# A change to a kernel

A Trainium2 kernel in Tile. Each change is traced through the code before it is run; then its result is given, and at the end why.

## The inputs

From the reference program:

~~~python
D_MODEL = 1024
BATCH = 1
SEQ = 1024
DEPTH = 2
PLE_DIM = 256
N_EVEN = (DEPTH + 1) // 2
N_ODD = DEPTH // 2
A_WIDTH = D_MODEL // 2
A_GROUPS = 4
A_GROUP_DIM = A_WIDTH // A_GROUPS
A_CHUNK = 128
B_HEADS = 4
B_HEAD_DIM = (D_MODEL // 2) // B_HEADS
B_WIDTH = B_HEADS * B_HEAD_DIM
B_CONV = 4
B_CHUNK = 64
C_HEADS = 8
C_HEAD_DIM = D_MODEL // (2 * C_HEADS)
C_VALUE_DIM = 2 * C_HEAD_DIM
Q_BLOCK = 128
D_FF = 4 * D_MODEL
EVEN_IN = 2 * A_WIDTH + 4 * B_WIDTH + 2 * B_HEADS
NORM_EPS = 1e-6
RES_SCALE = 0.5
kernel_name = 'hybrid_gmlp_gdn_diffattn_trunk'
_drawn_inputs = setup_inputs
def setup_inputs(seed: int = 0) -> dict:
    key = jax.random.key(seed)
    ks = jax.random.split(key, 32)
    f32 = jnp.float32
    def normal(k, shape, scale):
        return jax.random.normal(k, shape, f32) * scale
    def gain(k, shape):
        return 1.0 + 0.1 * jax.random.normal(k, shape, f32)
    dt = jnp.exp(jax.random.uniform(ks[9], (N_EVEN, B_HEADS), f32,
                                    minval=math.log(1e-3), maxval=math.log(1e-1)))
    return {
        'x': normal(ks[0], (BATCH, SEQ, D_MODEL), 1.0),
        'p': normal(ks[1], (DEPTH, BATCH, SEQ, PLE_DIM), 1.0),
        'ln_mix_e': gain(ks[2], (N_EVEN, D_MODEL)),
        'w_in_e': normal(ks[3], (N_EVEN, D_MODEL, EVEN_IN), D_MODEL ** -0.5),
        'gmlp_v_gain': gain(ks[4], (N_EVEN, A_WIDTH)),
        'gmlp_ws': normal(ks[5], (N_EVEN, A_GROUPS, A_CHUNK, A_CHUNK), A_CHUNK ** -0.5),
        'gmlp_bs': gain(ks[6], (N_EVEN, A_GROUPS, A_CHUNK)),
        'gdn_conv': normal(ks[7], (N_EVEN, B_CONV, 3 * B_WIDTH), B_CONV ** -0.5),
        'gdn_a_log': jnp.log(jax.random.uniform(ks[8], (N_EVEN, B_HEADS), f32, minval=1.0, maxval=16.0)),
        'gdn_dt_bias': dt + jnp.log(-jnp.expm1(-dt)),
        'gdn_out_gain': gain(ks[10], (N_EVEN, B_HEAD_DIM)),
        'w_out_e': normal(ks[11], (N_EVEN, A_WIDTH + B_WIDTH, D_MODEL), (A_WIDTH + B_WIDTH) ** -0.5 * RES_SCALE),
        'ln_mix_o': gain(ks[12], (N_ODD, D_MODEL)),
        'w_qkv_o': normal(ks[13], (N_ODD, D_MODEL, 3 * C_HEADS * C_VALUE_DIM), D_MODEL ** -0.5),
        'attn_q_gain': gain(ks[14], (N_ODD, C_HEAD_DIM)),
        'attn_k_gain': gain(ks[15], (N_ODD, C_HEAD_DIM)),
        'diff_lambda': normal(ks[16], (N_ODD, 4, C_HEAD_DIM), 0.1),
        'attn_sub_gain': gain(ks[17], (N_ODD, C_VALUE_DIM)),
        'w_out_o': normal(ks[18], (N_ODD, C_HEADS * C_VALUE_DIM, D_MODEL), (C_HEADS * C_VALUE_DIM) ** -0.5 * RES_SCALE),
        'ln_mlp': gain(ks[19], (DEPTH, D_MODEL)),
        'w_mlp1': normal(ks[20], (DEPTH, D_MODEL, D_FF), D_MODEL ** -0.5),
        'w_mlp2': normal(ks[21], (DEPTH, D_FF, D_MODEL), D_FF ** -0.5 * RES_SCALE),
        'ln_ple': gain(ks[22], (DEPTH, D_MODEL)),
        'w_ple_gate': normal(ks[23], (DEPTH, D_MODEL, D_MODEL), D_MODEL ** -0.5),
        'w_ple_proj': normal(ks[24], (DEPTH, PLE_DIM, D_MODEL), PLE_DIM ** -0.5 * RES_SCALE),
    }
def setup_inputs(seed=0):
    import zlib
    import numpy as np
    out = dict(_drawn_inputs(seed))
    spreads = {}
    factors = {'gmlp_v_gain': 3.496,
     'attn_q_gain': 3.067,
     'attn_k_gain': 3.262,
     'ln_ple': 5.002,
     'diff_lambda': 3.143}
    for name, (base, spread) in spreads.items():
        noise = np.random.default_rng([zlib.crc32(name.encode()), seed]).standard_normal(out[name].shape)
        drawn = base * np.exp(spread * noise) if base else spread * noise
        out[name] = __import__('jax').numpy.asarray(drawn.astype(out[name].dtype))
    for name, factor in factors.items():
        out[name] = (out[name] * factor).astype(out[name].dtype)
    return out
~~~

## The kernel

This version passes the check below. Parts that the changes do not touch are left out, as marked.

~~~python
import contextlib
import functools
import itertools
import math
from contextlib import ExitStack
import concourse.bass as bass
import concourse.tile as tile
from concourse import mybir
from concourse.masks import make_identity
F32 = mybir.dt.float32
F32R = mybir.dt.float32r
AF = mybir.ActivationFunctionType
# ... lines 13 to 15 left out
DRAM = bass.MemoryType.DRAM
P = 128
D = 1024
S = 1024
KT = D // P
NT = S // P
HT = 512
EPS = 1e-6
TB = 4
RB = 8
AHEAD = 7
WB = 12
EARLY = 3000
LAG = 3
# ... lines 30 to 35 stand in the diff
IDLE = 6
# ... lines 37 to 43 stand in the diff
    def __init__(self, tc):
        self.tc, self.engine = tc, tc.nc.tensor
        self.fill = False
        self.start(0)
    def start(self, lag):
        self.lag, self.last, self.before = lag, None, [None] * lag
        self.floor = None
    def slot(self):
        self.before.append(self.last)
    def behind(self, inst, mark):
        self.tc.add_manual_dep(inst.ins, mark, mybir.DependencyInfo(mybir.DependencyClass.NoSync, mybir.DependencyReason.DATA), reason="order of issue")
    def _next(self, inst):
        self.mark = inst.ins.name
        if self.floor:
            self.behind(inst, self.floor)
        if not self.lag:
            return
        if not self.fill:
            self.last = inst.ins
        elif self.before[-self.lag] is not None:
            self.behind(inst, self.before[-self.lag].name)
# ... lines 65 to 68 left out
class Weight:
    def __init__(self, T, srcs, nk, m, lo_engine=None, per=2, raws=None):
        self.T, self.srcs, self.nk, self.m, self.per, self.raws = T, srcs, nk, m, per, raws or []
# ... lines 72 to 74 left out
    def split(self, upto=None):
        while len(self.tiles) < min(upto or self.pieces, self.pieces):
            if len(self.raws) == len(self.tiles):
                self.load()
            self.tiles.append(self.T.parts(self.raws[len(self.tiles)], self.lo_engine))
    def load(self):
        ks = slice(len(self.raws) * self.per, min(self.nk, (len(self.raws) + 1) * self.per))
        raw = self.T.raw(ks.stop - ks.start, self.m)
        for ap, c in self.srcs:
            self.T.nc.sync.dma_start(raw[:, :, c : c + ap.shape[1]], ap.rearrange("(k p) m -> p k m", p=P)[:, ks])
        self.raws.append(raw)
    def at(self, k, cols=slice(None)):
        return [x[:, k % self.per, cols] for x in self.tiles[k // self.per]]
class Ready(Weight):
# ... lines 89 to 91 left out
    def split(self, upto=None):
        while len(self.tiles) < min(upto or self.pieces, self.pieces):
            i = len(self.tiles)
            ring = ("w", WB) if i % 2 else ("raw", RB)
            parts = [self.T.wp.tile([P, 2, 256], F32R, tag=ring[0], name=self.T.nm("w"), bufs=ring[1]) for _ in range(2)]
            for j, t in enumerate(parts):
                self.T.nc.sync.dma_start(f32(t), self.dram[i, j])
            self.tiles.append(parts)
# ... lines 100 to 103 left out
class Trunk:
    def __init__(self, tc, ctx):
        self.tc, self.nc = tc, tc.nc
        nc = self.nc
        self.cp = ctx.enter_context(tc.tile_pool(name="const", bufs=1))
        self.wp = ctx.enter_context(tc.tile_pool(name="w", bufs=2))
        self.hp = ctx.enter_context(tc.tile_pool(name="hs", bufs=1))
        ctx.enter_context(tc.tile_pool(name="gap", bufs=1)).tile([P, 8], F32, name="gap")
        self.tp = ctx.enter_context(tc.tile_pool(name="tmp", bufs=TB))
        self.sp = ctx.enter_context(tc.tile_pool(name="small", bufs=2))
        self.rp = ctx.enter_context(tc.tile_pool(name="region", bufs=1))
        self.ps = ctx.enter_context(tc.tile_pool(name="ps", bufs=2, space=PSUM))
        self.wide = ("mm",)
        self.dp = ctx.enter_context(tc.tile_pool(name="dram", bufs=1, space=DRAM))
# ... lines 118 to 129 left out
    def nm(self, s):
        self.n += 1
        return f"{s}_{self.n}"
    def tmp(self, cols=HT):
        t = self.tp.tile([P, HT], F32, tag="t", name=self.nm("t"))
        return t if cols == HT else t[:, :cols]
    def slot(self, tag, shape, dt=F32, name="s"):
        return self.rp.tile(shape, dt, tag=tag, name=self.nm(name))
    def aux(self, shape, tag, name):
        return self.ps.tile(shape, F32, tag=tag, name=self.nm(name))
# ... lines 140 to 144 left out
    def raw(self, n, m):
        return self.wp.tile([P, n, m], F32, tag="raw", name=self.nm("raw"), bufs=RB)
    def parts(self, raw, lo_engine):
        hi, lo = (self.wp.tile(list(raw.shape), F32R, tag="w", name=self.nm("w"), bufs=WB) for _ in range(2))
# ... lines 149 to 155 left out
    def stream(self, projs, first=None):
        def load(j):
            if j < len(projs):
                if projs[j].ready is not None:
                    return Ready(self, projs[j].ready)
                return Weight(self, projs[j].srcs, KT, projs[j].m, projs[j].lo_engine)
# ... lines 162 to 177 left out
    def prepare(self, w_qkv):
        self.qk_dram = [self.dp.tile([4, 2, P, 2, 256], F32, name=self.nm("qk_dram")) for _ in range(8)]
        for hd in range(8):
            for i in range(4):
                raw = self.raw(2, 256)
                for j in range(2):
                    c = j * D + hd * P
                    self.nc.gpsimd.dma_start(raw[:, :, j * P : (j + 1) * P], w_qkv[2 * i * P : 2 * (i + 1) * P, c : c + P].rearrange("(k p) m -> p k m", p=P))
                for j, t in enumerate(self.parts(raw, self.nc.vector)):
                    self.nc.gpsimd.dma_start(self.qk_dram[hd][i, j], f32(t))
                yield
    def prepare_gate(self, wg):
        nc = self.nc
        self.gate_dram = self.dp.tile([7, 4, 2, P, HT], F32, name="gate_dram")
        def put(n, k, src):
            parts = [self.wp.tile([P, 1, HT], F32R, tag="w", name=self.nm("w"), bufs=WB)[:, 0] for _ in range(2)]
            for j, t in enumerate(self.split(src, *parts)):
                nc.gpsimd.dma_start(self.gate_dram[n - 1, k, j], f32(t))
        def get(t, j, l, k):
            nc.gpsimd.dma_start(t, wg[(4 * j + k) * P : (4 * j + k + 1) * P, l * HT : (l + 1) * HT])
        def tt(out, a, b, op=ALU.subtract):
            nc.vector.tensor_tensor(out, a, b, op)
        def fetch(k):
# ... lines 201 to 203 left out
            get(z, 0, 0, k)
# ... lines 205 to 207 left out
        for k in range(4):
            put(4, k, y)
            tt(y, x, y, ALU.add)
            yield
            put(5, k, y)
            tt(x, z, x)
            yield
            put(7, k, x)
            tt(y, y, z)
            get(x, 1, 0, k)
            yield
            put(1, k, z)
            yield
            put(6, k, y)
            yield
            put(2, k, x)
            tt(x, x, y)
            old = x
            if k < 3:
                x, y, z = fetch(k + 1)
# ... lines 228 to 233 stand in the diff
        mm(ps, lhsT=a[0], rhs=b[1], start=False, stop=False)
        mm(ps, lhsT=a[1], rhs=b[0], start=False, stop=last)
    def new_hs(self):
        self.hs_new = [[None] * KT, [None] * KT]
        self.sqs = [None, None]
        self.r, self.rb = [None, None], [None, None]
    def hs_parts(self, half, k):
        return [self.hp.tile([P, HT], F32R, tag=f"{u}{half}{k}", name=self.nm(u)) for u in ("hi", "lo")]
    def split(self, src, hi, lo, lo_engine=None):
        inst = self.nc.scalar.copy(hi, src)
        mark = self.casts.pop(0) if self.casts else None
        if mark:
            self.pe.behind(inst, mark)
        inst = (lo_engine or self.nc.vector).tensor_tensor(lo, src, f32(hi), ALU.subtract)
        if self.first_lo:
            self.pe.behind(inst, self.first_lo)
            self.first_lo = None
        self.split_mark = inst.ins.name
        return hi, lo
    def put_h(self, k, half, h, gain):
        nc = self.nc
        hi, lo = self.hs_parts(half, k)
        self.hi_mark = nc.scalar.activation(hi, h, AF.Copy, scale=gain).ins.name
        nc.vector.scalar_tensor_tensor(lo, h, gain, f32(hi), ALU.mult, ALU.subtract)
        self.hs_new[half][k] = (hi, lo)
    def add_square(self, half, h):
        nc = self.nc
        if self.sqs[half] is None:
            self.sqs[half] = self.sp.tile([P, HT], F32, tag=f"sqs{half}", name=self.nm("sqs"), bufs=1)
            nc.scalar.activation(self.sqs[half], h, AF.Square)
        else:
            sq = self.tmp()
            nc.scalar.activation(sq, h, AF.Square)
            nc.vector.tensor_tensor(self.sqs[half], self.sqs[half], sq, ALU.add)
# ... lines 268 to 270 left out
    def rms(self, half, sqs, ms=None, rows=True, far=False, pt=None):
        nc = self.nc
        if ms is None:
            pt = self.aux_ps() if pt is None else pt
            for t in range(4):
                self.pe.matmul(pt[:, t : t + 1], lhsT=sqs[:, t * P : (t + 1) * P], rhs=self.ones[:, 0:1], start=True, stop=True)
            ms = self.sp.tile([P, 4], F32, tag="ms", name=self.nm("ms"))
            nc.vector.tensor_scalar(ms, pt[:, 0:4], 1.0 / D, EPS, ALU.mult, ALU.add)
        r = self.sp.tile([P, 4], F32, tag=f"r{half}", name=self.nm("r"))
        nc.gpsimd.tensor_tensor(r, ms, self.mhalf[:, 0:4], ALU.pow)
        rb = None
        if rows and far:
            d = self.dp.tile([4, P], F32, name=self.nm("rd"))
            nc.sync.dma_start(d.rearrange("t p -> p t"), r)
            rb = self.sp.tile([P, HT], F32, tag=f"rb{half}", name=self.nm("rb"), bufs=1)
            nc.sync.dma_start(rb, d.rearrange("t p -> (t p)").partition_broadcast(P))
        elif rows:
            rb = self.row(half, r)
        return r, rb
    def row(self, half, r):
# ... lines 291 to 293 left out
        rb = self.sp.tile([P, HT], F32, tag=f"rb{half}", name=self.nm("rb"), bufs=1)
        self.nc.scalar.copy(rb, pb)
        return rb
    def mlp(self, x, x_tags, gain, w1, w2, gain_next, h_dram, p, last, side=iter(()), gates=iter(())):
# ... lines 298 to 301 left out
        def tt(out, a, b, op):
            nc.vector.tensor_tensor(out, a, b, op)
            return out
        def large(tags):
            hi, lo = (self.slot(t, [P, 4, HT], F32R, "t") for t in tags)
            return [(hi[:, k], lo[:, k]) for k in range(4)]
        def operands():
# ... lines 309 to 318 left out
            t1s = []
# ... lines 320 to 330 left out
        us, g11s, marks, beside = {}, {}, [], []
        def load(out, src):
            self.pe.behind(nc.sync.dma_start(out, src), marks[-AHEAD])
# ... lines 334 to 340 left out
        def product(raws, b, ps=None):
            a = [self.parts(raw, nc.vector) for raw in raws]
            new = not ps
            ps = ps or [self.mm_ps() for _ in range(2)]
            for i in range(2):
                for k in range(4):
                    self.mm3(ps[i], [y[:, k % 2, i * P : (i + 1) * P] for y in a[k // 2]], b[k], new and k == 0, k == 3, not new)
                marks.append(self.pe.mark)
            for g, n in beside:
                if not n or len(marks) // 2 % n:
                    next(g, None)
            return ps
# ... lines 353 to 473 left out
        self.rb[1] = self.rms(1, self.sqs_last)[1]
# ... lines 475 to 491 left out
        for _ in gates:
            pass
        pT = self.split_p(p)
        accs = [self.slot(f"A{i}", [P, 4, HT], F32, "acc") for i in range(4)]
        acc = [[accs[2 * h + m // 4][:, m % 4] for h in range(2)] for m in range(KT)]
# ... lines 497 to 504 left out
            return self.hp.tile([P, 1, HT], F32, tag=f"{('hi', 'lo')[k % 2]}{half}{k // 2}", name=self.nm("keep"))
# ... lines 506 to 528 left out
        def product2(n, ps, new=False, beside={}):
# ... lines 530 to 546 left out
        def add(m0, h, ps, done=lambda m, h: None):
            for q in range(4):
                tt(acc[m0 + q][h], acc[m0 + q][h], ps[q], ALU.add)
            for q in range(4):
                done(m0 + q, h)
        def square(m, h):
            self.add_square(h, acc[m][h])
        def put(m, h):
            self.put_h(m, h, acc[m][h], gain_next[:, m : m + 1])
            square(m, h)
# ... lines 557 to 568 left out
        rms = {6: lambda: self.take_hs(0, rows=not last, far=True)}
# ... lines 570 to 595 left out
        hi = self.slot("A4", [P, 2, S], F32R, "phi")
        lo = self.slot("A5", [P, 2, S], F32R, "plo")
        src = p.rearrange("(t p) f -> p t f", p=P)
# ... lines 599 to 610 left out
        raw = self.tmp().rearrange("p (k m) -> p k m", k=2)
        nc.sync.dma_start(raw, wpj[:, j * 256 : (j + 1) * 256].rearrange("(k p) m -> p k m", p=P))
        hi = self.slot(f"c{2 * j}", [P, 2, 256], F32R, "wph")
        nc.scalar.copy(hi, raw)
        lo = self.slot(f"c{2 * j + 1}", [P, 2, 256], F32R, "wpl")
# ... lines 616 to 619 left out
        R = range(4)
        t1 = self.t1
        rings = itertools.cycle((("w", WB), ("raw", RB), ("w", WB), ("raw", RB), ("w", WB)))
        hs, rb, sqs = list(self.hs), list(self.rb), self.sqs[1]
        b11, b21, t1s, b22 = hs[0][0:4], hs[0][4:], hs[1][0:4], hs[1][4:]
        self.new_hs()
        def load(n):
            a = []
            for k in R:
                a.append([])
                for j in range(2):
                    tag, bufs = next(rings)
                    a[k].append(self.wp.tile([P, 1, HT], F32R, tag=tag, name=self.nm("w"), bufs=bufs)[:, 0])
                    nc.sync.dma_start(f32(a[k][j]), self.gate_dram[n - 1, k, j])
            return a
        def tt(out, a, b, op=ALU.add):
            nc.vector.tensor_tensor(out, a, b, op)
            return out
# ... lines 638 to 642 left out
        def product(q, a, b, ps, new=False):
            for k in R:
                self.mm3(ps, [y[:, q * P : (q + 1) * P] for y in a[k]], b[k], new and k == 0, k == 3, not new)
            return ps
        def bank():
            return self.aux([P, HT], "sc", "mm")
        def close(h, m, ps, plus=None):
# ... lines 650 to 662 left out
        def put(m, h):
            self.put_h(m, h, acc[m][h], gain_next[:, m : m + 1])
# ... lines 665 to 673 left out
        t2s = right(0, 0, lambda k: scaled(t1[k], 4 + k, 1, t1[k], ALU.subtract))
# ... lines 675 to 685 left out
        t3s = right(0, 4, make_t3)
        t4s = right(1, 0, lambda k: scaled(t1[k], 4 + k, 0, t1[k], ALU.subtract))
        rb[1] = self.rms(1, sqs, far=True)[1]
        both = self.slot("B", [P, 2, HT], F32, "v")
# ... lines 690 to 717 left out
        R = range(4)
        a11, a12, a22 = self.hs[0][0:4], self.hs[0][4:], self.hs[1][4:]
        v_dram = self.dp.tile([NT, P, D], F32, name="v_dram")
        def tt(a, b, op=ALU.add, out=None):
            out = a if out is None else out
            nc.vector.tensor_tensor(out, a, b, op)
            return out
# ... lines 725 to 748 left out
        def product(ps, a, b, new=False):
            for k in R:
                for q in R:
                    self.mm3(ps[q], [y[:, q * P : (q + 1) * P] for y in a[k]], b[k], new and k == 0, k == 3, not new)
# ... lines 753 to 769 left out
        u.append(self.sp.tile([P, HT], F32, tag="rb0", name=self.nm("u"), bufs=1))
# ... lines 771 to 781 left out
        t4s = right(lambda k: tt(raw(1, 0, k), t2[k]))
# ... lines 783 to 789 left out
        t2s = right(lambda k: t2[k])
# ... lines 791 to 798 left out
        t1s = right(lambda k: t1[k])
# ... lines 800 to 812 left out
        t3s = right(make_t3)
# ... lines 814 to 827 left out
        R = range(4)
        def tt(out, a, b, op):
            nc.vector.tensor_tensor(out, a, b, op)
            return out
# ... lines 832 to 862 left out
        def product(q, a, b, ps=None):
            new = ps is None
            ps = self.mm_ps() if new else ps
            for k in R:
                self.mm3(ps, [y[:, q * P : (q + 1) * P] for y in a[k]], b[k], new and k == 0, k == 3, not new)
            return ps
        def projected(i, q, wp, cols=slice(0, HT)):
# ... lines 870 to 880 left out
        def gate(i, q, ps, plus, cols=slice(0, HT)):
# ... lines 882 to 887 left out
        def put(i, l, q, y, pp, pt, cols=slice(0, HT)):
            nc.vector.scalar_tensor_tensor(y[:, cols], y[:, cols], 1.0, pp[:, cols], ALU.add, ALU.mult)
            nc.vector.scalar_tensor_tensor(y[:, cols], y[:, cols], 0.5, pt[:, cols], ALU.mult, ALU.add)
            nc.sync.dma_start(o[:, 4 * i + q, l * HT + cols.start : l * HT + cols.stop], y[:, cols])
# ... lines 892 to 895 left out
        wp = weight_p(0)
        pss = [product(q, a11, b11) for q in R]
        u = [self.sp.tile([P, HT], F32, tag=f"rb{h}", name=self.nm("u"), bufs=1) for h in range(2)]
        u.append(self.sp.tile([P, HT], F32, tag="sqs0", name=self.nm("u"), bufs=1))
# ... lines 900 to 903 left out
        u.append(self.sp.tile([P, HT], F32, tag="sqs1", name=self.nm("u"), bufs=1))
# ... lines 905 to 913 left out
        t4s = right(2, make_t4)
# ... lines 915 to 924 left out
        t2s = right(3, lambda k: t2[k])
# ... lines 926 to 937 left out
        t3s = right(4, make_t3)
# ... lines 939 to 947 left out
        t1s = right(5, make_t1)
# ... lines 949 to 954 left out
        wp = weight_p(1)
# ... lines 956 to 963 left out
        halves = slice(0, 256), slice(256, HT)
        ys = [gate(0, 3, pss[3], u[3], cols) for cols in halves]
        self.pe.floor = self.pe.mark
        pt = transposed(0, 1, 3)
        for y, cols in zip(ys, halves):
# ... lines 969 to 971 left out
        for _ in range(n):
            self.pe.matmul(self.unread, lhsT=self.ident, rhs=self.ident, start=True, stop=True)
    def load_x(self, rows, half, gain, h_dram, first_gain=None):
# ... lines 975 to 986 left out
        late, his = [], []
# ... lines 988 to 990 left out
        def bank(k):
            return self.aux([P, HT], "aux" if half else BANKS[k % 4], "aux")
# ... lines 993 to 1060 left out
    def attention(self, w_qkv, v_dram, w_out, gain_next, h_dram):
        nc = self.nc
        NB = NT
        hs, r = list(self.hs), list(self.r)
        self.mixed = [[None] * KT, [None] * KT]
        al = self.slot("B", [P, S], F32, "al")
        inst = nc.gpsimd.iota(al, pattern=[[1, S]], base=-(S - P), channel_multiplier=-1, allow_small_or_imprecise_dtypes=True)
# ... lines 1068 to 1152 left out
        class Block:
# ... lines 1154 to 1162 left out
                me.nm = self.sp.tile([P, 2, 2], F32, tag="nm", name=self.nm("nm"))
# ... lines 1164 to 1193 left out
            def value(me):
# ... lines 1195 to 1217 left out
                if hd < 7:
                    waiting.append((me.g, hd, hf))
# ... lines 1220 to 1249 left out
        for _ in range(16):
# ... lines 1251 to 1285 left out
        for g in range(8 * NB + 3):
# ... lines 1287 to 1308 left out
            if waiting and waiting[0][0] <= g - (4):
                _, i, hf = waiting.pop(0)
# ... lines 1311 to 1316 left out
        for _ in tail:
            pass
        for hf in range(2):
            for i in range(KA[hf], 7):
# ... lines 1321 to 1323 left out
    def mix_part(self, h, n, w_out, h_dram):
        nc = self.nc
        cols = slice(h * HT, (h + 1) * HT)
        res = []
        def load():
            if len(res) < KT:
                res.append(self.slot(f"c{len(res) % (4 if h else 2)}", [P, HT], F32, "res"))
                nc.sync.dma_start(res[-1], h_dram[len(res) - 1, :, cols])
        load()
        for m in range(KT):
            if m % 2 == 0:
                w = self.weight(w_out[0 : n * P, m * P : (m + 2) * P], n, 256)
            load()
            ps = self.mm_ps()
            for k in range(n):
                self.mm3(ps, w.at(k, slice((m % 2) * P, (m % 2 + 1) * P)), self.mixed[h][k], k == 0, k == n - 1)
                if k % 2:
# ... lines 1341 to 1346 stand in the diff
        n = KT - k0
        wide = 256 if n == KT else 512
        pss, place = {}, {}
        order = [(m, i) for m in range(KT) for i in range(n)]
        if late:
            order[: 2 * n] = sorted(order[: 2 * n], key=lambda o: (o[1] >= n - late, o))
        for m, i in order:
            ml = m % (wide // P)
            if i == 0:
                if ml == 0 and not k0:
                    w = self.weight(w_out[:, m * P : m * P + wide], n, wide)
                for row in range(k0, KT) if ml == 0 and k0 else ():
                    if (m, row) not in self.shared:
                        raw = self.raw(1, wide)
                        nc.sync.dma_start(raw[:, 0], w_out[row * P : (row + 1) * P, m * P : m * P + wide])
                        self.shared[m, row] = self.parts(raw, nc.vector)
                a = place[m] = acc(m)
                nc.sync.dma_start(a, h_dram[m, :, cols])
                pss[m] = self.mm_ps()
            a, ps = place[m], pss[m]
            k = (i + late) % n
# ... lines 1368 to 1387 left out
        self.sqs_last = self.sqs[h]
        if h == 0:
            if not k0:
                self.rb[0] = self.rms(0, self.sqs[0], far=True)[1]
            def norm(mark=None):
                lows = []
                for m in range(KT):
                    a = acc(m)
                    inst = nc.vector.scalar_tensor_tensor(a, a, gain_next[:, m : m + 1], self.rb[0], ALU.mult, ALU.mult)
                    if m > 1:
                        self.pe.behind(inst, lows[m - 2])
                    elif mark:
                        self.pe.behind(inst, mark)
                    hi, lo = self.hs_new[0][m] = self.hs_parts(0, m)
                    nc.scalar.copy(hi, a)
                    lows.append(nc.vector.tensor_tensor(lo, a, f32(hi), ALU.subtract).ins.name)
            if k0:
                with self.tc.high_priority(EARLY):
                    r0 = self.rms(0, self.sqs[0], rows=False)[0]
                    self.ones_mark = self.pe.mark
                def rows_first():
                    self.pe.floor = self.pe.mark
                    self.rb[0] = self.row(0, r0)
# ... lines 1411 to 1413 left out
                self.rows_first = rows_first
            else:
                self.norm_first = norm
        yield
# ... lines 1418 to 1424 stand in the diff
        HD = 128
        mk = self.cp.tile([P, 192], F32, name="mk")
        eye, nm1, lm = mk[:, 0:32], mk[:, 32:64], mk[:, 64:192].rearrange("p (l j) -> p l j", j=32)
        carved = [self.slot(f"c{12 + i}", [P, 512], F32, "carved") for i in range(2)]
# ... lines 1429 to 1440 left out
        hs, r, rb = self.hs, self.r, self.rb
        hs_first = self.hs_new[0]
        self.mixed = [[None] * KT, [None] * KT]
        def rt(t):
            return r[t // 4][:, t % 4 : t % 4 + 1]
        aux = self.aux
        def flat(ap):
            return ap.rearrange("p a b -> p (a b)")
# ... lines 1449 to 1472 left out
        def gates():
# ... lines 1474 to 1489 left out
            parts = self.tmp(P).rearrange("p (k q x) -> p k q x", k=2, q=2)
# ... lines 1491 to 1511 left out
        def proj_qkv(i, j, hfs):
            def units(w):
                for hf in hfs:
                    if (i, hf) not in qkv:
                        qkv[i, hf] = self.slot(f"A{i + 3 * hf}", [P, G, HT], F32, "qkv")
                    first = (i, hf, j) == (1, 0, 0)
# ... lines 1518 to 1581 left out
        def beside(main, side, every, start=0):
            for n, x in enumerate(main):
                if n >= start and n % every == 0:
                    next(side, None)
                yield x
        def proj_uv(col, j):
            def units(w):
                for t2 in range(4):
                    def done(ps):
# ... lines 1591 to 1639 left out
        def gate(hf, hs):
            gu, gv = guv[0, hf], guv[1, hf]
            for t in range(4):
# ... lines 1643 to 1645 left out
                for i in hs:
                    a = gu[:, t, i * HD : (i + 1) * HD]
                    nc.vector.scalar_tensor_tensor(a, ps[:, i], bs[:, i : i + 1], a, ALU.add, ALU.mult)
# ... lines 1649 to 1655 left out
        def first_gates():
            yield from norm_v(0)
            load_u(0)
            yield from put_b(0)
            yield from norm_v(1)
            yield from gate(0, (0, 1))
            yield from gate(0, (2, 3))
        gating = first_gates()
        def second_gates():
# ... lines 1665 to 1676 stand in the diff
                pt = aux([P, 4, P], ("aux", "sc")[hf * (1 - i % 2)], "pab")
                for t in range(4):
                    self.pe.transpose(pt[:, t], qkv[0, hf][:, i, t * P : (t + 1) * P], self.ident)
                put_ab(hf, 4 + i, pt)
                yield
        spill = self.dp.tile([NC, 2, P, G * P], F32, name="spill")
        diag = self.dp.tile([2, 2, 2, NC // 2, G, 32, 32], F32, name="diag")
        am_dram = self.dp.tile([2, NC // 2 * G, P, P], F32, name="am_dram")
        xt_dram = self.dp.tile([2, NC // 2 * G, P, P], F32, name="xt_dram")
        def of_chunk(d, c):
            return d[c % 2, c // 2 * G : c // 2 * G + G].rearrange("h i j -> i h j")
        def blocks(d, u, rows, cols, n=slice(None)):
            return d[u, n, rows, cols].rearrange("n i j -> i n j")
# ... lines 1690 to 1694 left out
        def inverse_length(l2, name, n=1):
            nc.vector.tensor_scalar(l2, l2, 4 * EPS, None, ALU.add)
            rn = self.sp.tile([P, n * G], F32, tag=name, name=self.nm(name), bufs=3)
# ... lines 1698 to 1705 left out
        def scale(hf):
            cs = slice(4 * hf, 4 * hf + 4)
            rk = inverse_length(flat(lengths[hf]), "rk", 4).rearrange("p (c h) -> p c h", h=G)
            sc = scales[hf] = self.sp.tile([P, 4, G], F32, tag="sc", name=self.nm("sc"), bufs=2)
# ... lines 1710 to 1738 left out
        def system(c):
            am, k, sc = ring[:, c % 4], part(1, c), scales[c // 4][:, c % 4]
# ... lines 1741 to 1751 left out
        def solve():
# ... lines 1753 to 1769 left out
            for j in range(1, 31):
                n = 31 - j
                o = t[:, 0 : n * j].rearrange("p (i n) -> p i n", n=j)
                inst = nc.vector.tensor_tensor(o, a[:, j + 1 :, j : j + 1].to_broadcast([P, n, j]), x[:, j : j + 1, 0:j].to_broadcast([P, n, j]), ALU.mult)
# ... lines 1774 to 1789 left out
            def product(*a, **k):
                nonlocal last
                self.pe.floor = last
                self.pe.matmul(*a, start=True, stop=True, **k)
                self.pe.floor = None
# ... lines 1795 to 1878 left out
        def step(c, st):
# ... lines 1880 to 1898 left out
            if c < NC - 1:
# ... lines 1900 to 1905 left out
                states.append(st2)
            po = aux([P, G, HD], "sc", "po2")
# ... lines 1908 to 1910 left out
            outs.append((c, o, vn, rq))
            yield
        def emit_out(c, o, vn, rq):
            sq = vn
            nc.scalar.activation(sq, o, AF.Square)
            so = self.sp.tile([P, G], F32, tag="so", name=self.nm("so"))
# ... lines 1917 to 1920 left out
            fo = self.sp.tile([P, G], F32, tag="fo", name=self.nm("fo"))
            nc.gpsimd.tensor_tensor(fo, so, self.mhalf[:, 0:G], ALU.pow)
            nc.vector.scalar_tensor_tensor(fo, fo, HD ** -0.5, rq, ALU.mult, ALU.mult)
            for h in range(G):
                nc.scalar.activation(o[:, h], o[:, h], AF.Copy, scale=fo[:, h : h + 1])
            assert "z1" in made
# ... lines 1927 to 1944 stand in the diff
            proj_qkv(1, 0, (1,)), proj_qkv(2, 1, (0, 1)),
            proj_uv(1, 0), proj_uv(1, 1), proj_qkv(2, 0, (1,)), proj_qkv(0, 0, (0,)), proj_qkv(0, 1, (0, 1)),
            proj_z(1), proj_qkv(0, 0, (1,)), proj_uv(0, 0), proj_uv(0, 1)], first), mixing())
# ... lines 1948 to 1953 stand in the diff
            while done < n:
                next(fill, None)
# ... lines 1956 to 1961 stand in the diff
        rows_of_rest()
        for t, c in ((U, 0), (V, P), (mk, 2 * P)):
            nc.sync.dma_start(t, masks[:, c : c + t.shape[1]])
        pump(64)
        for t, ap in ((dtb, dt_bias), (nea, a_log), (og, o_gain)):
            nc.sync.dma_start(t, ap.partition_broadcast(P))
        nc.vector.tensor_scalar(og, og, 0.5, None, ALU.mult)
        for _ in rest_of_x:
            pass
        pump(96)
        sums = self.slot("A3", [P, 2, HT], F32R, "sums")
        others = sums[:, 0].rearrange("p (h t) -> p h t", h=G)
        with self.tc.high_priority(EARLY):
            gates()
        spatial_weights()
        pump(108)
        def run(g, slot=True):
            with self.tc.high_priority(EARLY):
                end = next(g, 1)
            if not end and slot:
                self.pe.slot()
        def out():
            with self.tc.high_priority(EARLY):
# ... lines 1985 to 1989 left out
        def chunk(st, front, n, parts=SLOTS):
# ... lines 1991 to 2002 left out
        for i, n in enumerate(share(FILLA, len(SYSTEMS))):
# ... lines 2004 to 2007 left out
            pump(done + n)
        for n in share(FILLB, 10):
            next(solver)
            self.pe.slot()
            pump(done + n)
        next(solver, None)
        self.pe.slot()
        pump(done + 3)
        self.wide = ("mm",)
# ... lines 2017 to 2022 left out
        for c in range(NC):
            f = prep(c + 1) if c + 1 < NC else none
            run(f, False)
            chunk(step(c, states[c]), f, FILLS[c])
            if "z1" in made:
                out()
        self.pe.start(0)
        while outs:
# ... lines 2031 to 2037 stand in the diff
          w_mlp2, ln_ple, w_ple_gate, w_ple_proj, masks, out):
    with ExitStack() as ctx:
        T = Trunk(tc, ctx)
        nc = tc.nc
        h_dram = T.dp.tile([KT, P, S], F32, name="h_dram")
        xs = x[0].rearrange("(h u t p) f -> h u p t f", h=2, u=2, p=P)
        def rows(half, behind_first=None):
            tiles = [T.slot(("A1", "A2", "A4", "A5")[2 * half + u], [P, 2, D], F32, "x") for u in range(2)]
            n = 2 * D // HT if half == 0 else 2
            for c in range(n):
                cols = slice(c * D // n, (c + 1) * D // n)
                for u in range(2):
                    queue = nc.scalar if half == 0 and c < 2 and u else nc.sync
                    queue.dma_start(tiles[u][:, :, cols], xs[half, u, :, :, cols])
# ... lines 2052 to 2054 left out
                if half == 0:
                    first.load()
            return [tiles[t // 2][:, t % 2] for t in range(4)]
        cols = T.cp.tile([P, P], F32, name="cols")
        vr = T.tmp()
        T.unread = T.aux([P, P], "sc", "idle")
        T.idle(IDLE)
        first = Weight(T, [(w_in_e[0][:, 1536:1792], 0)], KT, 256)
        x0 = rows(0, lambda: nc.scalar.dma_start(vr[0:8, 0:P], ln_mix_e[0].rearrange("(k p) -> k p", p=P)))
        def first_gain():
            pt = T.aux([P, HT], "sc", "aux")
            T.pe.transpose(pt[:, 0:8], vr[0:8, 0:P], T.ident[0:8, 0:8])
            T.first_lo = nc.vector.tensor_copy(cols[:, 0:8], pt[:, 0:8]).ins.name
        gain = [cols[:, i : i + 8] for i in (0, 8, 24, 40, 16, 32)]
        conv = cols[:, 48:96].rearrange("p (t m) -> p t m", m=12)
        lam_init = 0.8 - 0.6 * math.exp(-0.3)
        T.new_hs()
        for _ in T.load_x(x0, 0, gain[0], h_dram, first_gain):
            pass
        x1 = []
        def rows_of_rest():
            x1.extend(rows(1))
            vr = T.tmp()
# ... lines 2078 to 2080 left out
            nc.sync.dma_start(vr[40:48, 0:P], ln_mix_o[0].rearrange("(k p) -> k p", p=P))
            nc.sync.dma_start(vr[48:96, 0:P], gdn_conv[0].rearrange("t (m p) -> (t m) p", p=P))
            nc.sync.dma_start(vr[96:100, 0:P], gmlp_bs[0])
            pt = T.aux_ps()
# ... lines 2085 to 2091 stand in the diff
            accs = [None] * 4
            def acc_of(m, h):
                i = 2 * h + m // 4
                if accs[i] is None:
                    accs[i] = T.slot((ACC[i] if layer else f"A{i}"), [P, 4, HT], F32, "acc")
                return accs[i][:, m % 4]
            if layer:
# ... lines 2099 to 2109 stand in the diff
            if layer:
                T.ple_out(pT, acc, gain[5], w_ple_gate[1], w_ple_proj[1], out[0])
                break
            T.ple(pT, acc, w_ple_proj[0], gain[2], gain[3], h_dram)
            T.wide = ("mm", "tr", "aux", "sc")
            v_dram = T.values(acc, gain[3], w_qkv_o[0])
            T.wide = ("mm",)
            T.attention(w_qkv_o[0], v_dram, w_out_o[0], gain[4], h_dram)
_INS = ['x', 'p', 'ln_mix_e', 'w_in_e', 'gmlp_v_gain', 'gmlp_ws', 'gmlp_bs', 'gdn_conv', 'gdn_a_log', 'gdn_dt_bias',
        'gdn_out_gain', 'w_out_e', 'ln_mix_o', 'w_qkv_o', 'attn_q_gain', 'attn_k_gain', 'diff_lambda', 'attn_sub_gain',
        'w_out_o', 'ln_mlp', 'w_mlp1', 'w_mlp2', 'ln_ple', 'w_ple_gate', 'w_ple_proj']
_OUTS = [((1, 1024, 1024), 'float32')]
def _masks():
# ... lines 2123 to 2127 left out
    parts = [p <= j, p > j, q == i, -level[0].astype(np.float32)] + level[1:]
    return np.ascontiguousarray(np.concatenate([a.astype(np.float32) for a in parts], axis=1))
def kernel(**inputs):
# ... lines 2131 to 2137 left out
    for name in _INS + ['masks']:
        a = _np.ascontiguousarray(inputs[name]) if name != 'masks' else _masks()
        arrays[f"in_{name}_dram"] = a
        args.append(nc.dram_tensor(f"in_{name}_dram", a.shape, _mybir.dt.from_np(a.dtype), kind="ExternalInput").ap())
    for i, (shape, dtype) in enumerate(_OUTS):
        dt = _mybir.dt.from_np(_np.dtype(dtype))
        args.append(nc.dram_tensor(f"out_{i}_dram", shape, dt, kind="ExternalOutput").ap())
# ... lines 2145 to 2148 left out
~~~

## The check

Each version is built for the chip and then run in the instruction-level simulator with its race detector on. The run must end, and the outputs must be finite and agree with the reference within bounds. A version can fail by a data race, a semaphore race, a deadlock, NaN or inf, wrong values, a read of memory that it has not written, or a refusal by the build. The simulator fills memory that was never written with NaN and refuses most reads of bytes that still belong to an earlier tile. Tile gives a tile its slot at its first write; tiles of one tag take their slots in the order in which the code first writes them, while other ready work may be reordered; a deadlock over slots is found when the kernel is built. The race detector takes semaphore waits and drains, with what follows from them, as order. Queue order serves between TensorE's matmuls and transposes, except in the row-tile case below; on another engine it does not order a compute instruction's write after an earlier compute instruction's read, whatever the distance. It also counts as data races, when nothing orders them, two engines on one PSUM bank and 32-partition quadrant, reads included; two matmuls from different row tiles of one tiling mode into one bank and quadrant; and two Pool instructions in which different Q7 cores both read or both write the same 16 partitions, the cores being counted from each operand's start partition. A wait on an engine's compute instruction covers its earlier compute instructions. Most reads of SBUF or PSUM bytes last written under another tensor's name are refused, padding included.

## Change 1, to the kernel above

~~~diff
--- before.py
+++ after.py
@@ -30,6 +30,7 @@
 KA = (6,5)
 ACC = "A2", "A0", "A1", "A3"
 NQK = 112
+BEFORE = 260
 MARKS = ((224, NQK),)
 TAIL = 210
 FILLA, FILLB, FILLC, FILLD = 62, 36, 25, 29
@@ -37,7 +38,7 @@
 WAIT = 3, 1
 BANKS = "aux", "aux", "tr", "tr"
 SYSTEMS = "k0 k1,k2 k3 d0,d1 s0,d2 s1 k4,d3 s2 k5,s3 k6 k7,d4 d5,d6 s4,d7 s5,s6,s7,,,,".split(",")
-FILLS = (20, 20, 20, 20, 26, 26, 28, 28)
+FILLS = (18, 18, 18, 18, 24, 26, 30, 30)
 def f32(ap):
     return ap.bitcast(F32)
 class Ordered:
@@ -228,6 +229,54 @@
             yield
             put(3, k, old)
             yield
+    def prepare_mix(self, w):
+        nc = self.nc
+        self.mix_dram = self.dp.tile([7, 4, 2, P, HT], F32, name="mix_dram")
+        late = []
+        def put(n, k, src):
+            for out, t in late:
+                nc.gpsimd.dma_start(out, t)
+            late.clear()
+            both = self.slot("B", [P, 2, HT], F32R, "wm")
+            for j, t in enumerate(self.split(src, both[:, 0], both[:, 1])):
+                late.append((self.mix_dram[n - 1, k, j], f32(t)))
+        def get(t, j, l, k):
+            nc.gpsimd.dma_start(t, w[(4 * j + k) * P : (4 * j + k + 1) * P, l * HT : (l + 1) * HT])
+        def tt(out, a, b, op=ALU.subtract):
+            nc.vector.tensor_tensor(out, a, b, op)
+        def pair(k):
+            x, y = (self.sp.tile([P, HT], F32, tag=f"sqs{i}", name=self.nm("wm"), bufs=1) for i in range(2))
+            get(x, 1, 1, k)
+            get(y, 0, 1, k)
+            return x, y
+        x, y = pair(0)
+        yield
+        for k in range(4):
+            put(4, k, x)
+            tt(y, y, x, ALU.add)
+            yield
+            z = self.tmp()
+            get(z, 0, 0, k)
+            put(5, k, y)
+            yield
+            put(1, k, z)
+            tt(y, y, z)
+            yield
+            put(6, k, y)
+            tt(x, x, y)
+            yield
+            put(7, k, x)
+            get(x, 1, 0, k)
+            yield
+            put(2, k, x)
+            tt(x, x, y)
+            yield
+            put(3, k, x)
+            if k < 3:
+                x, y = pair(k + 1)
+            yield
+        for out, t in late:
+            nc.gpsimd.dma_start(out, t)
     def mm3(self, ps, a, b, first, last, more=False):
         mm = functools.partial(self.pe.matmul, skip_group_check=more)
         mm(ps, lhsT=a[0], rhs=b[0], start=first, stop=False)
@@ -1341,6 +1390,108 @@
                     yield
             nc.vector.tensor_tensor(res[m], res[m], ps, ALU.add)
             nc.sync.dma_start(h_dram[m, :, cols], res[m])
+    def mix_seven(self, h_dram, gain_next, gates, halves, t1s, t2s, side):
+        nc = self.nc
+        R = range(4)
+        rings = ("w", WB), ("w", WB), ("raw", RB), ("raw", RB)
+        accs = {}
+        def acc(m, h):
+            i = m // 4, h
+            if i not in accs:
+                accs[i] = self.slot((("A1", "A0"), ("A2", "A3"))[h][m // 4], [P, 4, HT], F32, "acc")
+                for j in range(4):
+                    nc.sync.dma_start(accs[i][:, j], h_dram[4 * (m // 4) + j, :, h * HT : (h + 1) * HT])
+            return accs[i][:, m % 4]
+        def load(n):
+            a = []
+            for k in R:
+                tag, bufs = rings[k]
+                a.append([self.wp.tile([P, 1, HT], F32R, tag=tag, name=self.nm("w"), bufs=bufs)[:, 0] for _ in range(2)])
+                for j, t in enumerate(a[k]):
+                    nc.sync.dma_start(f32(t), self.mix_dram[n - 1, k, j])
+            return a
+        def product(q, a, b, ps, new=False):
+            for k in R:
+                self.mm3(ps, [y[:, q * P : (q + 1) * P] for y in a[k]], b[k], new and k == 0, k == 3, not new)
+                yield
+        def bank(tag):
+            return self.aux([P, HT], tag, "mm")
+        def add(m, h, ps, done=False):
+            t = acc(m, h)
+            nc.vector.tensor_tensor(t, t, ps, ALU.add)
+            if done:
+                self.add_square(h, t)
+                nc.sync.dma_start(h_dram[m, :, h * HT : (h + 1) * HT], t)
+        def third():
+            a[3] = load(3)
+            for q in R:
+                if q == 1:
+                    a[1] = load(1)
+                y = bank("mm")
+                yield from product(q, a[3], self.mixed[0][4:], y, True)
+                add(q, 0, y)
+            a[5] = load(5)
+        a = {}
+        t3s = []
+        for k in R:
+            u, v = self.tmp(), self.tmp()
+            nc.sync.dma_start(u, halves[k])
+            nc.sync.dma_start(v, halves[4 + k])
+            nc.vector.tensor_tensor(u, v, u, ALU.subtract)
+            t3s.append(self.split(u, *self.hs_parts(0, k)))
+        for n, _ in enumerate(third()):
+            if n > 1:
+                next(gates, None)
+            yield
+        for _ in gates:
+            yield
+        x = [bank(t) for t in ("mm", "tr", "mm", "tr")]
+        for q in R:
+            yield from product(q, a[1], self.mixed[1][0:4], x[q], True)
+            add(q, 1, x[q])
+        a[6] = load(6)
+        for q in R:
+            y = bank("aux")
+            yield from product(q, a[5], t1s, y, True)
+            add(q, 0, y)
+            add(4 + q, 0, y)
+        a[7] = load(7)
+        for q in R:
+            yield from product(q, a[6], t2s, x[q])
+            add(q, 0, x[q], True)
+        a[2] = load(2)
+        for q in R:
+            yield from product(q, a[7], t3s, x[q])
+            add(4 + q, 0, x[q], True)
+        a[4] = load(4)
+        yield True
+        t4s = self.t4s
+        for q in R:
+            y = bank("sc")
+            yield from product(q, a[2], self.mixed[1][4:], y, True)
+            if q == 0:
+                self.rb[0] = self.rms(0, self.sqs[0], far=True)[1]
+            add(q, 1, y, True)
+        self.x0 = [acc(m, 0) for m in range(KT)]
+        next(side, None)
+        next(side, None)
+        for q in R:
+            yield from product(q, a[4], t4s, x[q])
+            if q == 0:
+                lows = []
+                for m in range(KT):
+                    t = self.x0[m]
+                    inst = nc.vector.scalar_tensor_tensor(t, t, gain_next[:, m : m + 1], self.rb[0], ALU.mult, ALU.mult)
+                    if m > 1:
+                        self.pe.behind(inst, lows[m - 2])
+                    hi, lo = self.hs_new[0][m] = self.hs_parts(0, m)
+                    nc.scalar.copy(hi, t)
+                    lows.append(nc.vector.tensor_tensor(lo, t, f32(hi), ALU.subtract).ins.name)
+            add(4 + q, 1, x[q], True)
+        for _ in range(3):
+            next(side, None)
+        self.sqs_last = self.sqs[1]
+        self.x1 = [acc(m, 1) for m in range(KT)]
     def mix_out(self, h, acc, w_out, h_dram, gain_next, k0=0, late=0):
         nc = self.nc
         cols = slice(h * HT, (h + 1) * HT)
@@ -1418,7 +1569,7 @@
     def normed(self, a, m, h, gain):
         self.nc.vector.scalar_tensor_tensor(a, a, gain[:, m : m + 1], self.rb[h], ALU.mult, ALU.mult)
         return a
-    def even_mix(self, first, rows_of_rest, rest_of_x, w_in, ws, bs, conv, a_log, dt_bias, v_gain, o_gain, masks, w_out, gain_next, h_dram):
+    def even_mix(self, first, rows_of_rest, rest_of_x, w_in, ws, bs, conv, a_log, dt_bias, v_gain, o_gain, masks, w_out, gain_next, h_dram, side):
         nc = self.nc
         NC = NT
         G = 4
@@ -1665,12 +1816,31 @@
             load_u(1)
             yield
             yield from gate(1, range(G))
+        halves = self.dp.tile([KT, P, HT], F32, name="halves")
+        t2_dram = self.dp.tile([4, P, HT], F32, name="t2_dram")
+        t1s, t2s = [], []
+        self.t4s = []
         def put_ab(hf, k, pt):
-            hi = self.hp.tile([P, HT], F32R, tag=f"hi{hf}{k}", name=self.nm("ahi"))
-            lo = self.hp.tile([P, HT], F32R, tag=f"lo{hf}{k}", name=self.nm("alo"))
-            nc.scalar.copy(hi, flat(pt))
-            nc.vector.tensor_tensor(lo, flat(pt), f32(hi), ALU.subtract)
-            self.mixed[hf][k] = (hi, lo)
+            if not hf:
+                t = self.tmp()
+                nc.scalar.copy(t, flat(pt))
+                nc.sync.dma_start(halves[k], t)
+            if hf or k > 3:
+                self.mixed[hf][k] = self.split(flat(pt), *self.hs_parts(hf, k))
+            if hf and k < 4:
+                u, v = self.tmp(), self.tmp()
+                nc.sync.dma_start(u, halves[k])
+                nc.vector.tensor_tensor(u, u, flat(pt), ALU.subtract)
+                t1s.append(self.split(u, *self.hs_parts(1, 4 + k)))
+                nc.sync.dma_start(v, halves[4 + k])
+                nc.vector.tensor_tensor(v, v, u, ALU.subtract)
+                t2s.append(self.split(v, *self.hs_parts(0, 4 + k)))
+                nc.sync.dma_start(t2_dram[k], v)
+            elif hf:
+                u = self.tmp()
+                nc.sync.dma_start(u, t2_dram[k - 4])
+                nc.vector.tensor_tensor(u, flat(pt), u, ALU.subtract)
+                self.t4s.append(self.split(u, *self.hs_parts(1, k - 4)))
         def put_b(hf):
             assert len(closed) >= 4 * (hf + 1)
             for i in range(G):
@@ -1927,18 +2097,11 @@
             nc.sync.dma_start(vn, z_dram[c].rearrange("p (h d) -> p h d", d=HD))
             nc.gpsimd.tensor_tensor(o, o, vn, ALU.mult)
             closed.append(c)
+        seven = []
         def mixing():
-            t = []
-            def acc(m):
-                if m % 4 == 0 and len(t) == m // 4:
-                    t.append(self.slot(("A1", "A0")[m // 4], [P, 4, HT], F32, "acc"))
-                return t[m // 4][:, m % 4]
             self.new_hs()
-            side = second_gates()
-            yield from beside(self.mix_out(0, acc, w_out, h_dram, gain_next, late=G), side, 4, 16)
-            for _ in side:
-                yield
-            self.x0 = [acc(m) for m in range(KT)]
+            seven.append(self.mix_seven(h_dram, gain_next, second_gates(), halves, t1s, t2s, side))
+            yield from iter(lambda: next(seven[0]), True)
         states = [state]
         fill = itertools.chain(self.stream([
             proj_qkv(1, 0, (0,)), proj_qkv(2, 0, (0,)), proj_qkv(1, 1, (0, 1)), proj_z(0),
@@ -1948,6 +2111,7 @@
         closed, valued = [], []
         outs = []
         done = 0
+        parts = self.prepare_mix(w_out)
         def pump(n):
             nonlocal done
             self.pe.fill = True
@@ -1956,6 +2120,8 @@
                 done += 1
                 if done % 5 == 0:
                     next(rest_of_x, None)
+                if done > BEFORE and done % 5 == 0:
+                    next(parts, None)
             self.pe.fill = False
         pump(2)
         self.wide = ("mm", "sc")
@@ -2031,7 +2197,10 @@
             emit_out(*outs.pop(0))
         for _ in fill:
             pass
-        for _ in put_b(1):
+        with self.tc.high_priority(EARLY):
+            for _ in put_b(1):
+                pass
+        for _ in seven[0]:
             pass
 def trunk(tc, x, p, ln_mix_e, w_in_e, gmlp_v_gain, gmlp_ws, gmlp_bs, gdn_conv, gdn_a_log, gdn_dt_bias, gdn_out_gain,
           w_out_e, ln_mix_o, w_qkv_o, attn_q_gain, attn_k_gain, diff_lambda, attn_sub_gain, w_out_o, ln_mlp, w_mlp1,
@@ -2085,7 +2254,8 @@
             T.pe.transpose(pt[:, 0:P], vr[:, 0:P], T.ident)
             nc.vector.tensor_copy(cols[:, 8:], pt[:, 8:P])
         rest = T.load_x(x1, 1, gain[0], h_dram)
-        T.even_mix(first, rows_of_rest, rest, w_in_e[0], gmlp_ws[0], cols[:, 96:100], conv, gdn_a_log[0], gdn_dt_bias[0], gmlp_v_gain[0], gdn_out_gain[0], masks, w_out_e[0], gain[1], h_dram)
+        side = T.prepare(w_qkv_o[0])
+        T.even_mix(first, rows_of_rest, rest, w_in_e[0], gmlp_ws[0], cols[:, 96:100], conv, gdn_a_log[0], gdn_dt_bias[0], gmlp_v_gain[0], gdn_out_gain[0], masks, w_out_e[0], gain[1], h_dram, side)
         T.attn_consts(attn_q_gain[0], attn_k_gain[0], diff_lambda[0], attn_sub_gain[0], lam_init)
         for layer in range(2):
             T.wide = ("mm", "tr")
@@ -2099,11 +2269,10 @@
                 T.new_hs()
                 for _ in T.mix_out(0, lambda m: acc_of(m, 0), w_out_o[0], h_dram, gain[4], KA[0]):
                     pass
-            side = iter(()) if layer else T.prepare(w_qkv_o[0])
-            for i, _ in enumerate(T.mix_out(1, lambda m: acc_of(m, 1), (w_out_e, w_out_o)[layer][0], h_dram, gain[3 * layer + 1], KA[1] * layer)):
-                if i > 24 and i % 8 == 4:
-                    next(side, None)
-            x = [[acc_of(m, 0) for m in range(KT)] if layer else T.x0, [acc_of(m, 1) for m in range(KT)]]
+            if layer:
+                for _ in T.mix_out(1, lambda m: acc_of(m, 1), w_out_o[0], h_dram, gain[4], KA[1]):
+                    pass
+            x = [[acc_of(m, h) for m in range(KT)] for h in range(2)] if layer else [T.x0, T.x1]
             T.wide = ("mm", "tr", "aux", "sc")
             acc, pT = T.mlp(x, ((ACC[0:2], ACC[2:4]) if layer else (("A1", "A0"), ("A2", "A3"))), gain[3 * layer + 1], w_mlp1[layer], w_mlp2[layer], gain[3 * layer + 2], h_dram, p[layer, 0], layer == 1, side, T.prepare_gate(w_ple_gate[0]) if layer == 0 else iter(()))
             T.wide = ("mm", "sc" if layer else "tr")
~~~

### Trace

1. Hunks in order.
   - Constants: `BEFORE = 260`; `FILLS` sums to 182, was 188.
   - `prepare_mix`: DRAM tile `mix_dram` [7,4,2,P,512], slot "B" as F32R [P,2,512], tags `sqs0`/`sqs1`, one tmp per k.
   - `mix_seven`: seven-product replacement. Rings "w"/"raw", accumulators A1, A0, A2, A3, banks mm, tr, aux, sc.
   - `put_ab`: DRAM `halves` and `t2_dram`, lists `t1s`, `t2s`, `t4s` in `hs_parts` tags.
   - `mixing`: builds `seven[0]`, runs it to its `yield True`.
   - `pump`: advances `parts` each fifth unit beyond 260.
   - Tail: `put_b(1)` at high priority, then `seven[0]` drained.
   - `trunk`: `side` built before `even_mix`; layer 0 takes `T.x0, T.x1`.

2. Weight algebra. With A11=W[0,0], A12=W[1,0], A21=W[0,1], A22=W[1,1] (row block, column block, transposed by lhsT): x=A22 goes to 4. y=A21+A22=S1 to 5. z=A11 to 1. y=S1-A11=S2 to 6. x=A22-S2=A11-A21=S3 to 7. x is reloaded as A12 and goes to 2, then A12-S2=S4 to 3. These are the Winograd left operands, in the right order.

3. Right operands, half 1 being the first column. `u = halves[k] - pt` is b0-b1 = T1. `v = halves[4+k] - u` is T2. `mix_seven` forms halves[4+k]-halves[k] = T3. Last, `flat(pt) - t2` is the negative of T4. Does that sign break C21 = U3 - P4? `product(q, a[4], t4s, x[q])` adds the negated operand onto U3, which supplies the minus sign.

4. Destinations. P3 goes to (q,0). P1 goes to (q,1), and P2 to (q,1). P5 goes to (q,0) and (4+q,0). U2 goes to (q,0), U3 to (4+q,0), U3-P4 to (4+q,1). All four blocks are complete. The `True` flags fall on each block's last addition: (q,0) at P6, (4+q,0) at P7, (q,1) at P2, (4+q,1) at P4. Squares and the `h_dram` stores therefore see final values.

5. PSUM. `x` holds two mm and two tr banks, each [P,512] fp32 = 2 KiB, one bank. P1 starts with `new`; P6, P7 and P4 continue with start=False, and `more` skips the group check. The Trainium skill's PSUM page says a matmul without `first_mm` adds where the bit is set and that VectorE reads do not change bits, so the partial reads leave accumulation intact. Nothing else starts in those banks while the tiles live. P3 uses mm and P5 aux; P2 uses sc. `rms` takes `aux_ps()`, whose bank is not printed.

6. `late` in `put`. Put 4 records two DMAs; put 5 first issues them, then takes slot "B" anew. The new tile's first write waits for those reads, as Tile releases a tile after its accessors. The final pair is issued after k=3. F32R tiles are written by ScalarE copy and VectorE subtract and read through `f32`, with no cast in the DMA. GpSimd touches SBUF and DRAM only.

7. In-place reuse. After `put(7, k, x)`, `get(x, 1, 0, k)` overwrites x by DMA. The split reads x on two engines; Tile tracks this as WAR and adds the waits. `put(2)` then reads the DMA's data.

8. Does every `mix_dram` piece precede its load in program order? `parts` needs 1 + 4*7 = 29 yields and a 30th advance for the last `late` pair. The first comes at done=265, the 30th at 410. Pumps reach 108+62+36+3 = 209; FILLC and FILLD bring 263 if both are pumped before the loop, and FILLS brings 445, so the generator can finish. `load(3)` needs `put(3, 3, x)` and the 30th advance. If each of the twelve 256-column projections gave 32 units, 384 in all, mixing would begin too early, reading the k=3 pieces of `mix_dram` unwritten. The unit yields of `proj_qkv`, `proj_uv` and `proj_z`, and the yield of `stream`, are left out. The count is not settled, and this stays the largest risk.

9. `halves` order. The first advance of `mix_seven` reads halves[0..7]; gate(0) and put_b(0) write them, both in `first_gates`. Its driver is left out. The old mix read k=4..7 first and k=0..3 from the ninth step, so the new need comes only a few units earlier. Within `second_gates`, halves[4+k] then precedes T2.

10. Shared hp tags. `t2s` takes hi0/lo0 4+k, held by mixed[0][4+k], while `third()` still reads it. Is that a cycle? The new write waits for the later P3 matmuls. Those need weights, mm banks and adds, none dependent on T2. Held tmps: v0, v1, v2 and u3 make four, so v3 waits for v0, which waits for P3's q=3 reads. Those do not need v3. A step tmp placed between could stretch the wait through `behind`, but step bodies are left out.
    - `t3s` takes hi0/lo0 0..3; mixed[0][0:4] is no longer created.
    - `t1s` takes 1,4..7 and mixed[1][4:] takes 1,4..7 in put_b(1). P5 reads t1s inside the part before `yield True`, drained by `for _ in fill` but emitted after P5 only if fill ends first; `for _ in fill` does precede `put_b(1)`.
    - `t4s` takes 1,0..3, after P1's reads of mixed[1][0:4].
    - hs_new[0] takes 0,4..7 and 0,0..3 after P6 and P7.

11. `iter(lambda: next(seven[0]), True)` stops at `yield True`. Plain yields give None and continue. `self.t4s` is read after resumption, when put_b(1) has appended four entries.

12. sqs tags. `pair(3)` allocates before `add_square` for half 0 at P6; Tile orders by release. `side` advances after `self.x0`, at most five times; the mlp takes the rest. `accs` load from `h_dram` before any store of the same rows, since each flagged store follows its own load. A2/A3 under half 1 wait for their earlier tenants; those lifetimes are mostly unprinted.

13. Weighing. Algebra, signs, accumulation and tag handover all close on printed lines. The riskiest new access is `load(3)` of `mix_dram` against the 30th advance of `parts`: no printed line closes it, and no printed line shows it failing. Second is the T2 wait on mixed[0][4+k], where P3 has no need of T2. The forecast is a pass, held with moderate doubt; the alternative would be an unwritten DRAM read.

Verdict before the run: it passes the check (chance of passing: 59 in 100).

### Result

The version produced NaN or inf.

~~~text
NonfiniteError: mix_dram_2850 has 65536 nan elements, 100%
~~~

## Trying a fix

Step 8 names the fault: `load(3)` outruns `parts`. The 65536 NaN elements are 128 × 512, one whole `mix_dram` piece never written. Draining `parts` when `mixing` starts puts every piece and the last `late` pair before all loads, whatever the unit count.

~~~diff
--- before.py
+++ after.py
@@ -2101,4 +2101,6 @@
         def mixing():
             self.new_hs()
+            for _ in parts:
+                pass
             seven.append(self.mix_seven(h_dram, gain_next, second_gates(), halves, t1s, t2s, side))
             yield from iter(lambda: next(seven[0]), True)
~~~

All 56 pieces now precede every `load(n)` in program order, and `pump` calls an exhausted generator harmlessly. The burst takes slot "B", `sqs0`, `sqs1` and at most a few tmps in sequence, and each earlier tile's DMAs are issued before its successor is written. A second fault may still hide in `halves`, in the T2 tag handover or in left-out step bodies, so moderate doubt remains. Chance of passing: 77 in 100.

The patched version passed the check.

The pass confirms that draining `parts` closes the unwritten read under the check; the patched version was not run on a chip. It cures the fault for any unit count. What it gives up is spacing: the advances still left come in one burst. The first try's "never written" reads too much into the message, which shows only that the piece was unwritten when read.

## Why change 1 failed

The slab is not named; the likely one is k = 3 of piece 3, which `prepare_mix` produces last and `third()` loads in its first advance. If the projections give 384 units, as their shapes suggest, advances fall at 265, 270 and so on to 380, 24 in all, before mixing starts, while the last write needs advance 30 at 410.

Tile orders a read after the writes that precede it in the program; it cannot make a read wait for a write that comes later. Before the change no `mix_dram` existed: `mix_out` loaded its weights straight from `w_out`, an input, so no count had to be met.

A chip would be harmed: the loads would fetch stale DRAM bytes as weights and give wrong results.

The trace in hindsight. Step 8 found the place and left it open as the largest risk. Its 410 for the thirtieth advance holds. But "FILLS brings 445, so the generator can finish" compares 410 with the end of pumping. The deadline is the first advance of `mix_seven`, because `load(3)` stands in `third()`, before its first yield.

The same step had the right comparison in hand: twelve 256-column weights, counted as 2 column tiles × 2 halves × 8 k, give 32 units each and 384 together, against 410. The yields inside the projections are not printed, so this stays an estimate. The printed order, `put(3, k, x)` as last piece and `load(3)` as first, and the absence of any drain or assert on `parts` in `mixing` all pointed to the failure. Step 13 then said "no printed line shows it failing" and forecast a pass. Its claim that the tag handover closes on printed lines also overstates: steps 10 and 12 themselves rest part of it on lines left out.

The second risk ranked in step 13, T2 waiting on `mixed[0][4+k]`, is unchanged in the patched version, so it is no fault under this check.

To carry over. When a generator advanced by a counter fills DRAM that another generator reads, compare the count at which each piece is written with the count at which the reader loads that piece, not with the total. A line that drains the producer before the first load settles it whatever the counts.
